# A change to a kernel

A Trainium2 kernel in Tile. Each change is traced through the code before it is run; then its result is given, and at the end why.

## The inputs

From the reference program:

~~~python
D_MODEL = 1024
BATCH = 1
SEQ = 1024
DEPTH = 1
GRID_W = 64
CTX_LEN = 256
S5_WIDTH = 512
S5_GROUP_CH = 16
S5_GROUPS = S5_WIDTH // S5_GROUP_CH
S5_STATE = 64
DT_MIN = 1e-3
DT_MAX = 1e-1
CONV_WIDTH = 512
CONV_K = 3
N_EXPERT_GROUPS = 4
EXPERTS_PER_GROUP = 8
N_EXPERTS = N_EXPERT_GROUPS * EXPERTS_PER_GROUP
EXPERT_FF = 512
TOP_K_IN_GROUP = 2
EXPERT_BLOCK = 128
IN_PROJ_WIDTH = S5_WIDTH + 3 * CONV_WIDTH + 2 * D_MODEL
ALPHA = (2.0 * DEPTH) ** 0.25
BETA = (8.0 * DEPTH) ** -0.25
LN_EPS = 1e-6
POS_BASE = 10000.0
kernel_name = 'hybrid_s5_shortconv_hmoe_prefix_block'
~~~

The reference program's inputs, by name, type and shape:

~~~text
x: float32 [1, 1024, 1024]
c: float32 [1, 1024]
ctx: float32 [1, 256, 1024]
c_ctx: float32 [1024]
w_ada: float32 [1, 1024, 6144]
b_ada: float32 [1, 6144]
w_in: float32 [1, 1024, 4096]
s5_log_dt_f: float32 [1, 32]
s5_a_re_f: float32 [1, 32, 64]
s5_a_im_f: float32 [1, 32, 64]
s5_b_re_f: float32 [1, 32, 64, 16]
s5_b_im_f: float32 [1, 32, 64, 16]
s5_c_re_f: float32 [1, 32, 16, 64]
s5_c_im_f: float32 [1, 32, 16, 64]
s5_log_dt_b: float32 [1, 32]
s5_a_re_b: float32 [1, 32, 64]
s5_a_im_b: float32 [1, 32, 64]
s5_b_re_b: float32 [1, 32, 64, 16]
s5_b_im_b: float32 [1, 32, 64, 16]
s5_c_re_b: float32 [1, 32, 16, 64]
s5_c_im_b: float32 [1, 32, 16, 64]
s5_d: float32 [1, 32, 16]
s5_w_glu_val: float32 [1, 512, 1024]
s5_w_glu_gate: float32 [1, 512, 1024]
conv_w: float32 [1, 3, 512]
conv_w_out: float32 [1, 512, 1024]
w_o: float32 [1, 1024, 1024]
ln1_g: float32 [1, 1024]
ln1_b: float32 [1, 1024]
router_w_group: float32 [1, 1024, 4]
router_b_group: float32 [1, 4]
router_w_expert: float32 [1, 1024, 32]
router_b_expert: float32 [1, 32]
exp_w_gate: float32 [1, 32, 1024, 512]
exp_w_up: float32 [1, 32, 1024, 512]
exp_w_down: float32 [1, 32, 512, 1024]
ln2_g: float32 [1, 1024]
ln2_b: float32 [1, 1024]
~~~

## The kernel

This version passes the check below. Parts that the changes do not touch are left out, as marked.

~~~python
import math
from contextlib import ExitStack
import concourse.bass as bass
import concourse.tile as tile
from concourse import mybir
from concourse.masks import make_identity
from concourse._compat import with_exitstack
F32 = mybir.dt.float32
F32R = mybir.dt.float32r
BF16 = mybir.dt.bfloat16
I32 = mybir.dt.int32
AF = mybir.ActivationFunctionType
ALU = mybir.AluOpType
AX = mybir.AxisListType
PSUM = bass.MemoryType.PSUM
DRAM = bass.MemoryType.DRAM
P = 128
T = 1024
D = 1024
NT = T // P
NK = D // P
NE = 32
FF = 512
NPAIR = 16
CH = 8
NJ = T // CH
NJC = 32
ALPHA = 2.0 ** 0.25
EPS = 1e-6
SLOTS = 128
NB = 8
SHIFT = 64.0
MAGIC = 12582912.0
# ... lines 34 to 41 left out
def block_kernel(ctx: ExitStack, tc: tile.TileContext, I, out):
    nc = tc.nc
    V, S, G, PE = nc.vector, nc.scalar, nc.gpsimd, nc.tensor
    def pool(stack, name, bufs=1, **kw):
        return stack.enter_context(tc.tile_pool(name=name, bufs=bufs, reuse_waits="tile", **kw))
    const = pool(ctx, "const")
    scratch = pool(ctx, "scratch", space=DRAM)
    ld = nc.sync.dma_start
    def dram(name, shape, dtype=F32):
        return scratch.tile(shape, dtype, tag=name, name=name)
    def sb(pl, name, shape, dtype=F32, **kw):
        return pl.tile(shape, dtype, tag=kw.pop("tag", name), name=name, **kw)
# ... lines 54 to 56 left out
    y_d = dram("y_d", [2 * T, D])
# ... lines 58 to 74 left out
    S.activation(sc, sc, AF.Silu)
    def split(hi, lo, src, eng=None):
        S.activation(hi, src, AF.Copy)
        (eng or V).tensor_tensor(lo, src, hi.bitcast(F32), op=ALU.subtract)
    def mm3(ps, a, b, first, last):
        PE.matmul(ps, a[0], b[0], start=first, stop=False)
        PE.matmul(ps, a[0], b[1], start=False, stop=False)
        PE.matmul(ps, a[1], b[0], start=False, stop=last)
    def ln_stats(pl, src):
        st = sb(pl, "st", [P, 2, 6])
        V.bn_stats(st[:, 0, :], src[:, 0:512])
        V.bn_stats(st[:, 1, :], src[:, 512:1024])
        mv = sb(pl, "mv", [P, 2])
        V.bn_aggr(mv, st)
        ve = sb(pl, "ve", [P, 1])
        V.tensor_scalar(ve, mv[:, 1:2], EPS, None, op0=ALU.add)
        rs = sb(pl, "rs", [P, 1])
        G.tensor_tensor(rs, ve, neghalf, op=ALU.pow)
        return mv[:, 0:1], rs
# ... lines 94 to 109 left out
    st1 = ExitStack()
    rawp = pool(st1, "raw", 2)
    lp = pool(st1, "ln", 2)
    wup = pool(st1, "wu")
    ps1 = pool(st1, "ps1", space=PSUM)
    def prep_small(sp):
        sh = [P, 2, NPAIR]
        def t(name):
            return sb(sp, name, sh, bufs=1)
        sa = sb(sp, "sa", [P, 6, NPAIR], bufs=1)
        S.dma_start(sa, I["s5_a"])
        sbm = sb(sp, "sbm", [P, 4, NPAIR, 16], bufs=1)
        S.dma_start(sbm, I["s5_b"])
        are, aim = sa[:, 0:2, :], sa[:, 2:4, :]
        dt, th, kk, mag, sn, cs, t1, t2 = (t(n) for n in ("dt", "th", "kk", "mag", "sn", "cs", "t1", "t2"))
        ki = sb(sp, "ki", sh, I32, bufs=1)
        def exp_to(o, x):
            V.tensor_scalar(x, x, 88.0, -87.0, op0=ALU.min, op1=ALU.max)
            V.tensor_scalar(kk, x, LOG2E, MAGIC, op0=ALU.mult, op1=ALU.add)
            V.tensor_scalar(kk, kk, MAGIC, None, op0=ALU.subtract)
            V.scalar_tensor_tensor(t1, kk, -LN2_HI, x, op0=ALU.mult, op1=ALU.add)
            V.scalar_tensor_tensor(t1, kk, -LN2_LO, t1, op0=ALU.mult, op1=ALU.add)
            V.tensor_scalar(ki, kk, 127.0, None, op0=ALU.add)
            V.tensor_scalar(ki, ki, 23, None, op0=ALU.logical_shift_left)
            V.tensor_scalar(o, t1, 1.0 / 5040, None, op0=ALU.mult)
            for n in (720, 120, 24, 6, 2, 1):
                V.scalar_tensor_tensor(o, o, 1.0 / n, t1, op0=ALU.add, op1=ALU.mult)
            V.scalar_tensor_tensor(o, o, 1.0, ki.bitcast(F32), op0=ALU.add, op1=ALU.mult)
# ... lines 138 to 141 left out
        V.tensor_scalar(kk, th, INV2PI, MAGIC, op0=ALU.mult, op1=ALU.add)
        V.tensor_scalar(kk, kk, MAGIC, None, op0=ALU.subtract)
        for c in (C1, C2, C3):
            V.scalar_tensor_tensor(th, kk, -c, th, op0=ALU.mult, op1=ALU.add)
        V.tensor_scalar(th, th, 0.5, None, op0=ALU.mult)
# ... lines 147 to 149 left out
        for n in range(5, 0, -1):
            sg = -1.0 if n % 2 else 1.0
            V.scalar_tensor_tensor(sn, sn, sg / math.factorial(2 * n + 1), t2, op0=ALU.add, op1=ALU.mult)
            V.scalar_tensor_tensor(cs, cs, sg / math.factorial(2 * n), t2, op0=ALU.add, op1=ALU.mult)
        V.scalar_tensor_tensor(t1, sn, 1.0, th, op0=ALU.add, op1=ALU.mult)
        V.tensor_scalar(cs, cs, 1.0, None, op0=ALU.add)
        V.scalar_tensor_tensor(sn, t1, 2.0, cs, op0=ALU.mult, op1=ALU.mult)
# ... lines 157 to 192 left out
        def bro(ap):
            return ap.unsqueeze(3).to_broadcast([P, 2, NPAIR, 16])
        bre, bim = sbm[:, 0:2], sbm[:, 2:4]
        V.tensor_tensor(bb[:, 0], bro(fr), bre, op=ALU.mult)
        V.tensor_tensor(b1, bro(fi), bim, op=ALU.mult)
        V.tensor_sub(bb[:, 0], bb[:, 0], b1)
        V.tensor_tensor(bb[:, 1], bro(fr), bim, op=ALU.mult)
        V.tensor_tensor(b1, bro(fi), bre, op=ALU.mult)
# ... lines 201 to 207 left out
    def ada_piece(n):
        w = sb(rawp, "raw", [P, NK, 256])
        ld(w, I["w_ada"][n])
        return w
    mt_ps = sb(ps1, "mt", [P, 16, 2])
    def mod_out(q):
        V.scalar_tensor_tensor(modT[:, q, :], mt_ps[:, q, :], 0.0 if q < 8 else 1.0,
                               bT[:, q:q + 1].to_broadcast([P, 2]), op0=ALU.add, op1=ALU.add)
    for x, n in enumerate((0, 4, 1, 5, 2, 6, 3, 7)):
        w = ada_piece(n)
        if x % 3 != 2:
# ... lines 219 to 221 left out
            mrow = sb(lp, "mrow", [2, 256])
            S.activation(mrow, pm, AF.Copy)
            for q in (2 * n, 2 * n + 1):
                PE.transpose(mt_ps[:, q, :], mrow[:, (q - 2 * n) * P:(q - 2 * n + 1) * P], ident[0:2, 0:2])
        else:
            acc = sb(lp, "acc", [P, 2, 256])
            for v in range(2):
# ... lines 229 to 231 left out
            for q in (2 * n, 2 * n + 1):
                for v in range(2):
                    PE.matmul(mt_ps[:, q, v:v + 1], acc[:, v, (q - 2 * n) * P:(q - 2 * n + 1) * P], ones, start=True, stop=True)
        for q in (2 * n, 2 * n + 1):
            mod_out(q)
# ... lines 237 to 240 left out
    def ln_tile(src, off, pos):
        xt = sb(lp, "xt", [P, D])
        ld(xt, src)
        if pos is not None:
            pp = sb(ps1, "tp", [P, 512], bufs=3)
            PE.matmul(pp, sel[:, pos, :], cemb, start=True, stop=True)
            G.tensor_tensor(xt[:, 0:512], xt[:, 0:512], posr, op=ALU.add)
            V.tensor_add(xt[:, 512:1024], xt[:, 512:1024], pp)
# ... lines 249 to 251 left out
        V.tensor_scalar(xn, xt, mu, rs, op0=ALU.subtract, op1=ALU.mult)
        which = 0 if pos is not None else 1
        for q in range(2):
            pt = sb(ps1, "tp", [P, 4, P], bufs=3)
# ... lines 256 to 259 left out
            for z in range(4):
                k = 4 * q + z
                S.activation(tm[:, z, :], pt[:, z, :], AF.Identity,
                             scale=modT[:, 8 + k, which:which + 1], bias=modT[:, k, which:which + 1])
            a, b = hh[:, 4 * q:4 * q + 4, off:off + P], hl[:, 4 * q:4 * q + 4, off:off + P]
            V.tensor_copy(a, tm)
            (G if q else V).tensor_tensor(b, tm, a.bitcast(F32), op=ALU.subtract)
    CO = T - 2 * P
    for j in range(2):
# ... lines 269 to 271 left out
    for i in range(2):
        w = sb(rawp, "raw", [P, 4, 512])
        ld(w, I["w_u"][i])
        for z in range(2):
            split(wuh[:, 4 * i + 2 * z:4 * i + 2 * z + 2], wul[:, 4 * i + 2 * z:4 * i + 2 * z + 2], w[:, 2 * z:2 * z + 2], G)
    for m in range(4):
        pu = sb(ps1, "pu", [P, 512], bufs=2)
        for k in range(NK):
            mm3(pu[:, 0:256], (wuh[:, k, m * P:(m + 1) * P], wul[:, k, m * P:(m + 1) * P]),
                (hh[:, k, CO:T], hl[:, k, CO:T]), k == 0, k == NK - 1)
        ut = sb(lp, "ut", [P, 256], bufs=1)
        S.activation(ut, pu[:, 0:256], AF.Copy)
        ucj = sb(wup, "ucj", [NJC, 8, CH, 16])
        for q in range(2):
# ... lines 286 to 292 left out
        for z in range(8):
            PE.transpose(pt[:, z * NJC:(z + 1) * NJC], ucj[:, z].rearrange("p s c -> p (s c)"), ident[0:NJC, 0:NJC])
        split(uch[:, 8 * m:8 * m + 8], ucl[:, 8 * m:8 * m + 8], pt[:, 0:256].rearrange("p (a b) -> p a b", a=8))
    for i in range(NT):
        ln_tile(I["x"][i], i * P, i)
        pu = sb(ps1, "pu", [P, 512], bufs=2)
        for k in range(NK):
            mm3(pu, (hh[:, k, i * P:(i + 1) * P], hl[:, k, i * P:(i + 1) * P]), (wuh[:, k, :], wul[:, k, :]), k == 0, k == NK - 1)
        S.activation(uj[:, :, i, :], pu.rearrange("p (g c) -> p g c", c=16), AF.Copy)
    st1.close()
    gp = ExitStack()
# ... lines 304 to 307 left out
    def gemm_unit(u):
        w = sb(rawq, "raw", [P, NK, P])
        ld(w, I["w_r"][u])
        wh, wl = sb(wq, "wh", [P, NK, P], F32R), sb(wq, "wl", [P, NK, P], F32R)
        split(wh, wl, w, G)
        pg = [sb(ps2, f"g{n}", [P, 512], bufs=2) for n in range(2)]
        for n in range(2):
            for k in range(NK):
                mm3(pg[n], (wh[:, k, :], wl[:, k, :]), (hh[:, k, n * 512:(n + 1) * 512], hl[:, k, n * 512:(n + 1) * 512]),
                    k == 0, k == NK - 1)
        return pg
    def merge_unit(u):
        pg = gemm_unit(12 + u)
        for n in range(2):
            sg = sb(sgp, "sg", [P, 512])
            S.activation(sg, pg[n], AF.Sigmoid)
            S.dma_start(sig_d[u, :, n * 512:(n + 1) * 512], sg)
    pp = ExitStack()
    sp = pool(pp, "prep")
# ... lines 327 to 334 left out
    QN = 4
    full = [P, QN, CH, 16]
    def cmul(eng, n, q, tab, d, lo, a, b, c_, d_, op_re, op_im):
        sl = slice(QN * q, QN * q + QN)
        def pw(r):
            return tab[:, d, r, sl, lo:lo + CH].unsqueeze(3).to_broadcast(full)
        def mt(ap):
            return ap[:, sl].unsqueeze(2).to_broadcast(full)
        re, im, x, y = (sb(sp, f"c{n}{z}", full) for z in "rixy")
        eng.tensor_tensor(re, pw(0), mt(a), op=ALU.mult)
# ... lines 345 to 348 left out
        eng.tensor_tensor(im, im, y, op=op_im)
        return re, im
    def store(dst, hi, lo):
        for n, s_ in enumerate((hi, lo)):
            ld(dst(n), s_.bitcast(F32))
    def prep_v(q, d):
        tab, lo = (pd, 1) if d == 0 else (pa, 0)
        br, bi = bb[:, 0, d], bb[:, 1, d]
        vv = cmul(V, 0, q, tab, d, lo, br, bi, bi, br, ALU.subtract, ALU.add)
        for r in range(2):
            pt = sb(ps2, "t", [P, 4, P], bufs=4)
            for z in range(4):
                PE.transpose(pt[:, z, :], vv[r][:, z].rearrange("p a b -> p (a b)"), ident)
            svh, svl = sb(sp, "svh", [P, 8, 64], F32R, bufs=2), sb(sp, "svl", [P, 8, 64], F32R, bufs=2)
            split(svh, svl, pt.rearrange("p z (g n) -> p (z g) n", g=2))
            dr = (2 * d + r) * 64
            store(lambda n: w_d[n, 8 * q:8 * q + 8, :, dr:dr + 64].rearrange("g s n -> s g n"), svh, svl)
    def prep_r(q):
        kk = sb(sp, "kk", [32, QN, 17, 16])
        sl = slice(QN * q, QN * q + QN)
        bps = []
        for d in range(2):
# ... lines 371 to 376 left out
        for z in range(QN):
            for n, (d, r) in enumerate(((0, 0), (0, 1), (1, 0), (1, 1))):
                PE.matmul(k0[:, z, :], bps[d][:, r, z, :], (scm[:, d] if r == 0 else ncim[:, d])[:, QN * q + z, :],
                          start=(n == 0), stop=(n == 3))
        dd = sb(sp, "dd", [32, QN, 16])
# ... lines 382 to 384 left out
        for d in range(2):
            tab, lo = (pa, 1) if d == 0 else (pd, 0)
            cr, ci, ni = scm[:, d], scm[:, 2 + d], ncim[:, d]
            rr = cmul(G if d else V, d, q, tab, d, lo, cr, ci, ni, cr, ALU.subtract, ALU.subtract)
            pk = sb(ps2, "t", [P, 4, P], bufs=4)
            for z in range(4):
                for r in range(2):
                    PE.matmul(pk[0:32, z, :], bps[d][:, r, z, :],
                              rr[r][:, z].rearrange("p a b -> p (a b)"), start=(r == 0), stop=(r == 1))
            dst = kk[:, :, 9:17, :] if d == 0 else kk[:, :, 0:8, :]
            S.activation(dst, pk[0:32].rearrange("p a (t c) -> p a t c", t=CH), AF.Copy)
            for r in range(2):
                rh, rl = (sb(sp, f"r{x}", [P, QN, P], F32R, bufs=2) for x in "hl")
                split(rh, rl, rr[r].rearrange("p q a b -> p q (a b)"), G if r else V)
                store(lambda n: r_d[n, sl, :, 2 * d + r, :].rearrange("q p t -> p q t"), rh, rl)
        kh, kl = (sb(sp, f"k{x}", [32, QN, 272], F32R) for x in "hl")
        split(kh, kl, kk.rearrange("p q t c -> p q (t c)"))
        store(lambda n: k_d[n, sl].rearrange("q p x -> p q x"), kh, kl)
    def prep_m():
        for s in range(CH):
            for n in range(2):
                ld(w_d[n, :, s * 16:(s + 1) * 16, 256:384],
                   k_d[n].rearrange("q (h c) x -> (q h) c x", h=2)[:, :, (8 - s) * 16:(16 - s) * 16])
# ... lines 408 to 417 left out
    def s5_in(pr):
# ... lines 419 to 426 left out
        uh, ul = sb(s5w, "uh", [P, 2, P], F32R), sb(s5w, "ul", [P, 2, P], F32R)
        split(uh, ul, pt[:, 0:256].rearrange("p (a b) -> p a b", a=2))
        vj = sb(s5w, "vj", [P, 4, 2, 64])
        vjc = sb(s5w, "vjc", [NJC, 4, 2, 64])
        for h in range(2):
            g = 2 * pr + h
            pv = sb(ps2, "t", [P, 512], bufs=4)
            mm3(pv[:, 0:384], (uh[:, h, :], ul[:, h, :]), (wh[:, h, :], wl[:, h, :]), True, True)
            S.activation(vj[:, :, h, :], pv[:, 0:256].rearrange("p (a b) -> p a b", a=4), AF.Copy)
            V.tensor_copy(uj[:, g].rearrange("p s c -> p (s c)"), pv[:, 256:384])
            pc = sb(ps2, "t", [P, 512], bufs=4)
            mm3(pc[0:NJC, 0:256], (uch[:, g, :], ucl[:, g, :]), (wh[:, h, 0:256], wl[:, h, 0:256]), True, True)
            V.tensor_copy(vjc[:, :, h, :], pc[0:NJC, 0:256].rearrange("p (a b) -> p a b", a=4))
        pv = sb(ps2, "t", [P, 4, P], bufs=4)
# ... lines 441 to 444 left out
        for d in range(2):
            for src, dst, n in ((pv, vs, NJ), (pc, vc, NJC)):
                s_ = src[:, 2 * d:2 * d + 2, :]
                o_ = dst[:, 1:n + 1, :].rearrange("p j (d r q) -> p d r q j", d=2, r=2)[:, d, :, pr, :]
                if n == NJ:
                    S.activation(o_, s_ if d == 0 else s_[:, :, ::-1], AF.Copy)
                else:
                    V.tensor_copy(o_, s_ if d == 0 else s_[:, :, ::-1])
    def scan_step(buf, i):
        cur = buf[:, i, :].rearrange("p (d r q) -> p d r q", d=2, r=2)
        new = buf[:, i + 1, :].rearrange("p (d r q) -> p d r q", d=2, r=2)
        a = sb(s5w, "sa1", [P, 2, 2, NPAIR], bufs=2)
        b = sb(s5w, "sa2", [P, 2, 2, NPAIR], bufs=2)
        V.tensor_tensor(a, cur, ca, op=ALU.mult)
        V.tensor_tensor(b, cur[:, :, ::-1, :], cb, op=ALU.mult)
        V.tensor_tensor(new, new, a, op=ALU.add)
        V.tensor_tensor(new, new, b, op=ALU.add)
    def conv_unit(m):
        z = sb(cvp, "z", [P, T])
        pg = gemm_unit(m)
        for n in range(2):
            S.activation(z[:, n * 512:(n + 1) * 512], pg[n], AF.Copy)
        pg = gemm_unit(8 + m)
        v = sb(cvp, "v", [P, T])
# ... lines 469 to 471 left out
        w0, w1, w2 = (cw[:, q, m:m + 1] for q in range(3))
        S.activation(ac, v, AF.Copy, scale=w1)
        L = T - P
        V.scalar_tensor_tensor(ac[:, P:T], v[:, 0:L], w0, ac[:, P:T], op0=ALU.mult, op1=ALU.add)
        V.scalar_tensor_tensor(ac[:, 0:L], v[:, P:T], w2, ac[:, 0:L], op0=ALU.mult, op1=ALU.add)
        def edge(t_, t0):
            return t_[:, t0 * P:(t0 + 1) * P].rearrange("p (r j) -> p r j", j=8)
        a0, a7, v0, v7 = edge(ac, 0), edge(ac, 7), edge(v, 0), edge(v, 7)
        V.scalar_tensor_tensor(a0[:, :, 1:8], v7[:, :, 0:7], w0, a0[:, :, 1:8], op0=ALU.mult, op1=ALU.add)
        V.scalar_tensor_tensor(a7[:, :, 0:7], v0[:, :, 1:8], w2, a7[:, :, 0:7], op0=ALU.mult, op1=ALU.add)
        pg = gemm_unit(4 + m)
        for n in range(2):
            vb = sb(sgp, "sg", [P, 512])
            V.tensor_mul(vb, pg[n], ac[:, n * 512:(n + 1) * 512])
            S.dma_start(vb_d[m, :, n * 512:(n + 1) * 512], vb)
# ... lines 487 to 514 left out
    def readout(pr):
        r = rpad[pr % 2]
        for h in range(2):
            s_ = slice(64 * h, 64 * h + 64)
            for n in range(2):
                ld(r[s_, n, :, h * P:(h + 1) * P].bitcast(F32), r_d[n, pr, s_])
        sh_, sl_ = sb(rp, "ssh", [P, 4, P], F32R), sb(rp, "ssl", [P, 4, P], F32R)
        for d in range(2):
            src = vs[:, 0:NJ, :].rearrange("p j (d r q) -> p d r q j", d=2, r=2)[:, d, :, pr, :]
            if d == 1:
                src = src[:, :, ::-1]
            split(sh_[:, 2 * d:2 * d + 2], sl_[:, 2 * d:2 * d + 2], src, G)
        py = sb(ps2, "t", [P, 512], bufs=4)[:, 0:256]
        for dr in range(4):
            mm3(py, (sh_[:, dr, :], sl_[:, dr, :]), (r[:, 0, dr, :], r[:, 1, dr, :]), dr == 0, dr == 3)
        yv = uj[:, 2 * pr:2 * pr + 2].rearrange("p g s c -> p (g s c)")
        V.tensor_add(yv, yv, py)
    for m in range(4):
        conv_unit(m)
# ... lines 534 to 545 left out
    for m in range(4):
        for q in range(2):
            pt = sb(ps3, "tp", [P, 4, P], bufs=2)
            for z in range(4):
                PE.transpose(pt[:, z, :], ys[:, m, 4 * q + z, :], ident)
            split(yh[:, m, q * 512:(q + 1) * 512], yl[:, m, q * 512:(q + 1) * 512], pt.rearrange("p a b -> p (a b)"))
    ph3.close()
    mid.close()
    late = pool(ctx, "late")
    g2 = sb(late, "g2b", [P, D])
    lg = sb(late, "lg", [P, NT, 36])
    tbs = sb(late, "tbs", [P, NE, NB, 4], I32)
    nbi = sb(late, "nbi", [P, NE], I32)
    nbm = sb(late, "nbm", [P, 1], I32)
    mg = ExitStack()
# ... lines 561 to 566 left out
    ps4 = pool(ph4, "ps4", space=PSUM)
    fill = sb(gt, "fill", [P, NE * NB, 4], I32, bufs=1)
    G.memset(fill, -1)
    G.memset(fill[:, :, 2:4], 0)
    ld(tab_d, fill.rearrange("p a b -> p (a b)"))
    def ada_rest(q):
        w = sb(gt, "aw", [P, NK, 256], bufs=1)
        ld(w, I["w_ada"][8 + q])
        acc = sb(gt, "acc", [P, 256])
        V.tensor_scalar(acc, w[:, 0, :], sc[:, 0, 0:1], None, op0=ALU.mult)
        for k in range(1, NK):
            V.scalar_tensor_tensor(acc, w[:, k, :], sc[:, k, 0:1], acc, op0=ALU.mult, op1=ALU.add)
        pb = sb(ps4, "ab", [1, 256])
        PE.matmul(pb, ones, acc, start=True, stop=True)
        br, mr = sb(gt, "br", [1, 256]), sb(gt, "mr", [1, 256])
        ld(br, I["b_ada"][0:1, 2048 + q * 256:2048 + (q + 1) * 256])
        V.tensor_add(mr, pb, br)
        ld(mod_d[q // 4:q // 4 + 1, (q % 4) * 256:(q % 4 + 1) * 256], mr)
    vh, vl = sb(vp, "vh", [P, 4, T], F32R), sb(vp, "vl", [P, 4, T], F32R)
    for m in range(4):
        vb = sb(gt, "vb", [P, T])
        ld(vb, vb_d[m])
        split(vh[:, m], vl[:, m], vb, G)
    for m in range(NK):
        ws = []
        for x, nm in enumerate(("w_val", "w_gate", "w_cout")):
            w = sb(gw, "gr", [P, 4, P], bufs=3)
            ld(w, I[nm][m])
            a, b = sb(gw, f"wh{x}", [P, 4, P], F32R), sb(gw, f"wl{x}", [P, 4, P], F32R)
            split(a, b, w, G)
            ws.append((a, b))
        for n in range(2):
            c = slice(n * 512, (n + 1) * 512)
            sga, sgb = sb(gt, "sga", [P, 512]), sb(gt, "sgb", [P, 512])
            ld(sga, sig_d[m, :, c])
            ld(sgb, sig_d[8 + m, :, c])
            po, pv, pg = (sb(ps4, t_, [P, 512], bufs=2) for t_ in ("po", "pv", "pg"))
            for ps_, (a, b), (rh, rl) in ((po, ws[2], (vh, vl)), (pg, ws[1], (yh, yl)), (pv, ws[0], (yh, yl))):
                for k in range(4):
                    mm3(ps_, (a[:, k, :], b[:, k, :]), (rh[:, k, c], rl[:, k, c]), k == 0, k == 3)
            sgm = sb(gt, "sgm", [P, 512])
            S.activation(sgm, pg, AF.Sigmoid)
            G.tensor_tensor(sgm, sgm, sga, op=ALU.mult)
            V.tensor_mul(sgb, po, sgb)
            V.tensor_mul(sga, pv, sgm)
            V.tensor_add(sga, sga, sgb)
            split(mh[:, m, c], ml[:, m, c], sga)
        ada_rest(2 * m)
        ada_rest(2 * m + 1)
    ph4.close()
    yo.close()
    POOL_LO = (5,)
    ph5 = ExitStack()
    op = pool(ph5, "wo", side="right")
    o2 = pool(ph5, "o2", 2, side="right")
    q1 = pool(ph5, "rq", side="right")
    ps5 = pool(ph5, "ps5", space=PSUM)
    woh, wol = sb(op, "woh", [P, NK, D], F32R), sb(op, "wol", [P, NK, D], F32R)
    for i in range(NK):
        w = sb(o2, "ow", [P, D])
        ld(w, I["w_o"][i])
        split(woh[:, i], wol[:, i], w, G if i % 2 else V)
    bc = {}
    for n, nm in enumerate(("g1", "sh2", "sc2")):
        bc[nm] = sb(op, nm, [P, D])
        ld(bc[nm], mod_d[n].partition_broadcast(P))
    V.tensor_scalar(bc["sc2"], bc["sc2"], 1.0, None, op0=ALU.add)
    ld(g2, mod_d[3].partition_broadcast(P))
    l1g, l1b = sb(op, "l1g", [P, D]), sb(op, "l1b", [P, D])
    ld(l1g, I["ln1_g"].partition_broadcast(P))
    ld(l1b, I["ln1_b"].partition_broadcast(P))
    rw = sb(op, "rw", [P, NK, 36])
    ld(rw, I["w_rt"])
    rb = sb(op, "rb", [P, 36])
    ld(rb, I["b_rt"].partition_broadcast(P))
    ii = sb(q1, "ii", [P, P], I32)
    G.iota(ii, [[1, P]], base=0, channel_multiplier=0)
    iota = sb(q1, "iota", [P, P])
    V.tensor_copy(iota, ii)
    i64 = sb(q1, "i64", [P, 8])
    V.tensor_scalar(i64, iota[:, 0:8], -SHIFT, None, op0=ALU.add)
    ent = sb(q1, "ent", [P, NT, 2, 4], I32)
    G.memset(ent, 0)
    G.iota(ent[:, :, :, 0], [[P, NT], [0, 2]], base=0, channel_multiplier=1)
    G.iota(ent[:, :, :, 1], [[P, NT], [T, 2]], base=0, channel_multiplier=1)
    pid = sb(q1, "pid", [P, 1], I32)
    G.iota(pid, [[0, 1]], base=0, channel_multiplier=1)
    pidf = sb(q1, "pidf", [P, 1])
    V.tensor_copy(pidf, pid)
    lt = sb(q1, "lt", [P, P], BF16)
    V.tensor_scalar(lt, iota, pidf, None, op0=ALU.is_gt)
    onb = sb(q1, "onb", [P, P], BF16)
    V.memset(onb, 1.0)
    mb = sb(q1, "mb", [P, NT, NE], BF16)
    slot = sb(q1, "slot", [P, NT, 2], I32)
    tab_rows = tab_d.rearrange("s (r f) -> (s r) f", f=4)
    def route(i0, n):
        def t(name, *w):
            full_ = sb(q1, name, [P, 4] + list(w))
            return full_[:, 0:n]
        def bro(ap, w):
            return ap.to_broadcast([P, n, w])
        def first_max(vals, w, mx, oh, tmp, idx):
            io = i64[:, 0:w].unsqueeze(1).to_broadcast([P, n, w])
            V.tensor_reduce(mx, vals, axis=AX.X, op=ALU.max)
            V.tensor_tensor(tmp, vals, bro(mx, w), op=ALU.is_equal)
            V.scalar_tensor_tensor(tmp, tmp, -SHIFT, io, op0=ALU.mult, op1=ALU.add)
            V.tensor_reduce(idx, tmp, axis=AX.X, op=ALU.min)
            V.tensor_scalar(idx, idx, SHIFT, None, op0=ALU.add)
            V.tensor_tensor(oh, io, bro(idx, w), op=ALU.is_equal)
        ts = slice(i0, i0 + n)
        gl, el = lg[:, ts, 0:4], lg[:, ts, 4:36]
        gm, gi, go, gt_ = t("gm", 1), t("gi", 1), t("go", 4), t("gt", 4)
        first_max(gl, 4, gm, go, gt_, gi)
        ge, gs = t("ge", 4), t("gs", 1)
        V.tensor_tensor(ge, gl, bro(gm, 4), op=ALU.subtract)
# ... lines 683 to 687 left out
        V.tensor_reduce(em, es, axis=AX.X, op=ALU.max)
        V.tensor_tensor(ep, es, bro(em, 8), op=ALU.subtract)
        S.activation(ep, ep, AF.Exp)
        V.tensor_reduce(gs, ge, axis=AX.X, op=ALU.add)
        V.reciprocal(gs, gs)
        V.tensor_reduce(sm, ep, axis=AX.X, op=ALU.add)
        V.reciprocal(sm, sm)
        V.tensor_tensor(ep, ep, bro(sm, 8), op=ALU.mult)
# ... lines 696 to 700 left out
        k2 = t("k2", 2, 32)
        for x, o_ in enumerate((o1, o2_)):
            V.tensor_tensor(k2[:, :, x].rearrange("p n (g e) -> p n g e", g=4), go.unsqueeze(3).to_broadcast([P, n, 4, 8]),
                            o_.unsqueeze(2).to_broadcast([P, n, 4, 8]), op=ALU.mult)
        V.tensor_tensor(mb[:, ts], k2[:, :, 0], k2[:, :, 1], op=ALU.add)
        pr = sb(ps5, "rt", [P, NT, NE])
        for i in range(n):
            PE.matmul(pr[:, i, :], lt, mb[:, i0 + i, :], start=True, stop=(i0 + i == 0))
            for j in range(i0 + i):
                PE.matmul(pr[:, i, :], onb, mb[:, j, :], start=False, stop=(j == i0 + i - 1))
        ws = t("ws", 1)
        V.tensor_add(ws, m1, m2)
        V.reciprocal(ws, ws)
        V.tensor_mul(ws, ws, gs)
        wv = ent.bitcast(F32)
        for x, m_ in enumerate((m1, m2)):
            V.tensor_mul(wv[:, ts, x, 2:3], m_, ws)
        g64, bs, ps_, bk = t("g64", 1), t("bs", 2), t("ps", 2), t("bk", 2)
        V.tensor_scalar(g64, gi, 64.0, 72.0 * SHIFT, op0=ALU.mult, op1=ALU.add)
        V.scalar_tensor_tensor(bs, id2, 8.0, bro(g64, 2), op0=ALU.mult, op1=ALU.add)
        V.tensor_tensor(k2, k2, pr[:, 0:n].unsqueeze(2).to_broadcast([P, n, 2, NE]), op=ALU.mult)
        V.tensor_reduce(ps_, k2, axis=AX.X, op=ALU.add)
        V.tensor_scalar(bk, ps_, 1.0 / SLOTS, -63.5 / SLOTS, op0=ALU.mult, op1=ALU.add)
        V.tensor_scalar(bk, bk, MAGIC, None, op0=ALU.add)
        V.tensor_scalar(bk, bk, MAGIC, None, op0=ALU.subtract)
        V.scalar_tensor_tensor(bs, ps_, float(NE * NB), bs, op0=ALU.mult, op1=ALU.add)
        V.scalar_tensor_tensor(slot[:, ts], bk, 1.0 - SLOTS * NE * NB, bs, op0=ALU.mult, op1=ALU.add)
        for i in range(i0, i0 + n):
            for x in range(2):
                G.indirect_dma_start(out=tab_rows, out_offset=bass.IndirectOffsetOnAxis(ap=slot[:, i, x:x + 1], axis=0),
                                     in_=ent[:, i, x, :], in_offset=None, bounds_check=SLOTS * NE * NB - 1, oob_is_err=False)
    def affine(dst, src, mu, rs, gain, bias, eng):
        V.scalar_tensor_tensor(dst, src, mu, gain, op0=ALU.subtract, op1=ALU.mult)
        if eng is V:
            V.scalar_tensor_tensor(dst, dst, rs, bias, op0=ALU.mult, op1=ALU.add)
        else:
            S.activation(dst, dst, AF.Copy, scale=rs)
            G.tensor_tensor(dst, dst, bias, op=ALU.add)
    for i in range(NT):
        eng = G if i < NT - 1 else V
        xa = sb(o2, "xa", [P, D])
        ld(xa, xs_d[i])
        pm = [sb(ps5, f"pm{n}", [P, 512], bufs=2) for n in range(2)]
        for k in range(NK):
            for n in range(2):
                mm3(pm[n], (mh[:, k, i * P:(i + 1) * P], ml[:, k, i * P:(i + 1) * P]),
                    (woh[:, k, n * 512:(n + 1) * 512], wol[:, k, n * 512:(n + 1) * 512]), k == 0, k == NK - 1)
        tt = sb(o2, "tt", [P, D], bufs=1)
        for n in range(2):
            c = slice(n * 512, (n + 1) * 512)
            V.tensor_mul(tt[:, c], pm[n], bc["g1"][:, c])
            V.scalar_tensor_tensor(tt[:, c], xa[:, c], ALPHA, tt[:, c], op0=ALU.mult, op1=ALU.add)
        mu, rs = ln_stats(o2, tt)
        x1 = sb(o2, "x1", [P, D])
        affine(x1, tt, mu, rs, l1g, l1b, eng)
        ld(x1_d[i], x1)
        mu, rs = ln_stats(o2, x1)
        h2 = sb(o2, "h2", [P, D])
        affine(h2, x1, mu, rs, bc["sc2"], bc["sh2"], eng)
        ld(h2_d[i * P:(i + 1) * P, :], h2)
        ht = sb(o2, "ht", [P, NK, P], bufs=1)
        for q in range(2):
            pt = sb(ps5, "tp", [P, 4, P], bufs=2)
            for z in range(4):
                PE.transpose(pt[:, z, :], h2[:, (4 * q + z) * P:(4 * q + z + 1) * P], ident)
            S.activation(ht[:, 4 * q:4 * q + 4], pt, AF.Copy)
        pl = sb(ps5, "pl", [P, 36], bufs=1)
        for k in range(NK):
            PE.matmul(pl, ht[:, k, :], rw[:, k, :], start=(k == 0), stop=(k == NK - 1))
        V.tensor_add(lg[:, i, :], pl, rb)
        for a, n in ((0, 4), (4, 3), (7, 1)):
            if i == a + n - 1:
                route(a, n)
    pc = sb(ps5, "rt", [P, NT, NE])
    for i in range(NT):
        PE.matmul(pc[:, 0, :], onb, mb[:, i, :], start=(i == 0), stop=(i == NT - 1))
    V.tensor_scalar(nbi, pc[:, 0, :], 127.0, None, op0=ALU.add)
    V.tensor_scalar(nbi, nbi, 7, None, op0=ALU.logical_shift_right)
    V.tensor_reduce(nbm, nbi, axis=AX.X, op=ALU.max)
    ld(tbs.rearrange("p e b f -> p (e b f)"), tab_d)
    ph5.close()
    mg.close()
    mo = ExitStack()
    psm = pool(mo, "psm", space=PSUM)
    HB, RB = 7, 5
    raw = pool(mo, "mraw", RB)
    hip, lop = pool(mo, "mhi", HB), pool(mo, "mlo", HB)
    xgp = pool(mo, "xg")
    wk = pool(mo, "wk")
    xgs = [sb(xgp, f"xg{i}", [P, D]) for i in range(2)]
    xo = sb(xgp, "xo", [P, D])
    for x in xgs + [xo]:
        G.memset(x, 0.0)
    RAW, SP = {}, {}
    order = []
    for e in range(NE + 1):
        order += [(e, 0), (e, 1), (e - 1, 4), (e - 1, 5), (e, 2), (e, 3)]
    order = [x for x in order if 0 <= x[0] < NE]
    ahead = iter(order)
    def dma_w():
        x = next(ahead, None)
        if x is not None:
            RAW[x] = sb(raw, "raw", [P, 2048])
            ld(RAW[x], I["w_exp"][x[0], x[1]])
    def spl(e, i, refill=True):
        if e < NE:
            a, b = sb(hip, "hi", [P, 2048], F32R), sb(lop, "lo", [P, 2048], F32R)
            split(a, b, RAW.pop((e, i)), G if i in POOL_LO else V)
            SP[e, i] = (a, b)
            if refill:
                dma_w()
    def piece(e, i, k, n):
        w = n * k
        return tuple(t_[:, w:w + n] for t_ in SP[e, i])
    def gather(xg, e, b):
        if e < NE:
            G.indirect_dma_start(out=xg, out_offset=None, in_=h2_d,
                                 in_offset=bass.IndirectOffsetOnAxis(ap=tbs[:, e, b, 0:1], axis=0),
                                 bounds_check=T - 1, oob_is_err=False)
    def xhalf(xg, q, nm="x"):
        xh, xl = sb(wk, f"{nm}h{q}", [P, 4, P], F32R), sb(wk, f"{nm}l{q}", [P, 4, P], F32R)
        pt = sb(psm, "tp", [P, 4, P], bufs=2)
        for z in range(4):
            PE.transpose(pt[:, z, :], xg[:, (4 * q + z) * P:(4 * q + z + 1) * P], ident)
        split(xh, xl, pt)
        return xh, xl
    def half(e, q, xs, pgu):
        for ps_, o in zip(pgu, (0, 1)):
            for z in range(4):
                mm3(ps_, (xs[0][:, z, :], xs[1][:, z, :]), piece(e, 2 * q + o, z, FF), q == 0 and z == 0, q == 1 and z == 3)
    def act(pgu, nm="sg"):
        sg = sb(wk, nm, [P, FF])
        S.activation(sg, pgu[0], AF.Silu)
        V.tensor_mul(sg, sg, pgu[1])
        return sg
    def hsplit(hf, nm="h"):
        a, b = sb(wk, nm + "h", [P, 4, P], F32R), sb(wk, nm + "l", [P, 4, P], F32R)
        pt = sb(psm, "tp", [P, 4, P], bufs=2)
        for k in range(4):
            PE.transpose(pt[:, k, :], hf[:, k * P:(k + 1) * P], ident)
        split(a, b, pt)
        return a, b
    def ybanks():
        return [sb(psm, f"y{n}", [P, 512]) for n in range(2)]
    def down(e, hs):
        py = ybanks()
        for k in range(4):
            w = piece(e, 4 + k // 2, k % 2, D)
            for n in range(2):
                c = slice(n * 512, (n + 1) * 512)
                mm3(py[n], (hs[0][:, k, :], hs[1][:, k, :]), (w[0][:, c], w[1][:, c]), k == 0, k == 3)
        return py
    def emit(py, e, b):
        yt = sb(wk, "yt", [P, D])
        for n in range(2):
            S.activation(yt[:, n * 512:(n + 1) * 512], py[n], AF.Copy, scale=tbs[:, e, b, 2:3].bitcast(F32))
        G.tensor_tensor(yt, yt, g2, op=ALU.mult)
        G.indirect_dma_start(out=y_d, out_offset=bass.IndirectOffsetOnAxis(ap=tbs[:, e, b, 1:2], axis=0),
                             in_=yt, in_offset=None, bounds_check=2 * T - 1, oob_is_err=False)
    def second(e):
        pgu = ybanks()
        for q, xs in enumerate([xhalf(xo, q, "o") for q in range(2)]):
            half(e, q, xs, pgu)
        return act(pgu, "so")
    def third(e):
        emit(down(e, hsplit(sgo, "p")), e, 1)
    def more(e):
        sh = sb(wk, "shift", [P, NB - 2, 4], I32)
        V.tensor_copy(sh, tbs[:, e, 2:NB, :])
        V.tensor_copy(tbs[:, e, 1:NB - 1, :], sh)
        gather(xo, e, 1)
        emit(down(e, hsplit(second(e), "p")), e, 1)
    def load_nb(ap):
        return nc.values_load(ap, min_val=0, max_val=NB)
    ms = ExitStack()
    ms.enter_context(tc.manual_schedule())
    for i in range(RB):
        dma_w()
    gather(xgs[0], 0, 0)
    gather(xgs[1], 1, 0)
    gather(xo, 0, 1)
    sgo = sb(wk, "so", [P, FF])
    spl(0, 0)
    XA = xhalf(xgs[0], 0)
    XB = xhalf(xgs[0], 1)
    spl(0, 1)
    def new_gu():
        return sb(psm, "g", [P, FF], bufs=2), sb(psm, "u", [P, FF], bufs=2)
    GU = new_gu()
    half(0, 0, XA, GU)
    gather(xgs[0], 2, 0)
    spl(0, 2)
    spl(0, 3)
    XL = []
    for e in range(NE):
        nxt = e + 1 < NE
        nb = load_nb(nbi[0:1, e:e + 1])
        if nxt:
            XA = xhalf(xgs[(e + 1) % 2], 0)
        half(e, 1, XB, GU)
        spl(e + 1, 0)
        spl(e + 1, 1)
        sg = act(GU)
        spl(e, 4)
        with tc.If(nb > 1):
            sgo = second(e)
        gather(xo, e + 1, 1)
        if nxt:
            XB = xhalf(xgs[(e + 1) % 2], 1)
            GU = new_gu()
            half(e + 1, 0, XA, GU)
        gather(xgs[(e + 1) % 2], e + 3, 0)
        spl(e, 5)
        hs = hsplit(sg)
        spl(e + 1, 2)
        py = down(e, hs)
        spl(e + 1, 3)
        emit(py, e, 0)
        with tc.If(nb > 1):
            third(e)
    nbx = load_nb(nbm[0:1, :])
    with tc.If(nbx > 2):
        for e in range(NE):
            nb = load_nb(nbi[0:1, e:e + 1])
            with tc.If(nb > 2):
                for i in range(6):
                    RAW[e, i] = sb(raw, "raw", [P, 2048])
                    ld(RAW[e, i], I["w_exp"][e, i])
                    spl(e, i, False)
                with tc.For_i(2, nb, 1):
                    more(e)
    for i in range(4):
        t_ = sb(raw, "raw", [P, 2, D])
        ld(t_, x1_d[2 * i:2 * i + 2].rearrange("t p d -> p t d"))
        XL.append(t_)
    ms.close()
    l2 = sb(raw, "raw", [P, 2, D])
    ld(l2[:, 0], I["ln2_g"].partition_broadcast(P))
    ld(l2[:, 1], I["ln2_b"].partition_broadcast(P))
    yv = y_d.rearrange("(k t p) d -> t p k d", k=2, p=P)
    for i in range(NT):
        yt = sb(hip, "hi", [P, 2, D])
        ld(yt, yv[i])
        xa = XL[i // 2][:, i % 2]
        V.scalar_tensor_tensor(xa, xa, ALPHA, yt[:, 0], op0=ALU.mult, op1=ALU.add)
        V.tensor_add(xa, xa, yt[:, 1])
        mu, rs = ln_stats(wk, xa)
        affine(xa, xa, mu, rs, l2[:, 0], l2[:, 1], G if i % 2 == 0 and i < 6 else V)
        S.dma_start(out[i], xa)
    mo.close()
def _layout(inputs):
    import numpy as np
    f = {k: np.asarray(v) for k, v in inputs.items()}
    c = np.ascontiguousarray
    o = {}
    o["x"] = c(f["x"][0].reshape(NJ, CH, D).transpose(1, 0, 2))
    o["ctx"] = c(f["ctx"][0].reshape(NJC, CH, D).transpose(1, 0, 2).reshape(2, P, D))
    o["cvec"] = c(np.stack([f["c"][0].reshape(NK, P), f["c_ctx"].reshape(NK, P)], -1).transpose(1, 0, 2))
    o["w_ada"] = c(f["w_ada"][0].reshape(NK, P, 24, 256).transpose(2, 1, 0, 3))
    o["b_ada"] = c(f["b_ada"])
    o["b_adaT"] = c(f["b_ada"][0, :2048].reshape(16, P).T)
    w = f["w_in"][0]
    o["w_u"] = c(w[:, :512].reshape(2, 4, P, 512).transpose(0, 2, 1, 3))
    o["w_r"] = c(w[:, 512:].reshape(NK, P, 28, P).transpose(2, 1, 0, 3))
    def hn(a):
        return a.reshape((NPAIR, P) + a.shape[2:]).swapaxes(0, 1)
    a = []
    for nm in ("s5_a_re", "s5_a_im"):
        a += [hn(f[f"{nm}_{d}"][0]) for d in "fb"]
    a += [hn(np.repeat(f[f"s5_log_dt_{d}"][0][:, None], 64, 1)) for d in "fb"]
    o["s5_a"] = c(np.stack(a, 1))
    o["s5_b"] = c(np.stack([hn(f[f"s5_b_{r}_{d}"][0]) for r in ("re", "im") for d in "fb"], 1))
    o["s5_c"] = c(np.stack([hn(f[f"s5_c_{r}_{d}"][0].transpose(0, 2, 1)) for r in ("re", "im") for d in "fb"], 1))
    o["s5_d"] = c(f["s5_d"][0].reshape(NPAIR, 32).T)
    o["conv_w"] = c(f["conv_w"][0].reshape(3, 4, P).transpose(2, 0, 1))
    for n, k in (("w_val", "s5_w_glu_val"), ("w_gate", "s5_w_glu_gate"), ("w_cout", "conv_w_out")):
        o[n] = c(f[k][0].reshape(4, P, NK, P).transpose(2, 1, 0, 3))
    o["w_o"] = c(f["w_o"][0].reshape(NK, P, D))
    for n in ("ln1_g", "ln1_b", "ln2_g", "ln2_b"):
        o[n] = c(f[n][0])
    o["w_rt"] = c(np.concatenate([f["router_w_group"][0], f["router_w_expert"][0]], 1).reshape(NK, P, 36).transpose(1, 0, 2))
    o["b_rt"] = c(np.concatenate([f["router_b_group"][0], f["router_b_expert"][0]]))
    ex = np.empty((NE, 6, P, 2048), f["exp_w_gate"].dtype)
    for x, n in enumerate(("exp_w_gate", "exp_w_up")):
        ex[:, x:4:2] = f[n][0].reshape(NE, 2, 4, P, FF).transpose(0, 1, 3, 2, 4).reshape(NE, 2, P, 2048)
    ex[:, 4:6] = f["exp_w_down"][0].reshape(NE, 2, 2, P, D).transpose(0, 1, 3, 2, 4).reshape(NE, 2, P, 2048)
    o["w_exp"] = ex
    q = D // 4
    omega = (1.0 / (np.float32(10000.0) ** (np.arange(q, dtype=np.float32) / np.float32(q)))).astype(np.float32)
    r = np.arange(16, dtype=np.float32)[:, None] * omega
    cl = np.arange(64, dtype=np.float32)[:, None] * omega
# ... lines 992 to 997 left out
    o["eye"] = np.concatenate([np.eye(16, dtype=np.float32)] * 2)
    return o
def _build(nc, arrays):
    I = {n: nc.dram_tensor(f"in_{n}", a.shape, mybir.dt.from_np(a.dtype), kind="ExternalInput").ap()
         for n, a in arrays.items()}
    out = nc.dram_tensor("out_0", (NT, P, D), F32, kind="ExternalOutput").ap()
    with tile.TileContext(nc) as tc:
        block_kernel(tc, I, out)
def kernel(**inputs):
    import numpy as np
    import concourse.bacc as _bacc
    from concourse.bass_utils import run_bass_kernel_spmd as _run
    arrays = _layout(inputs)
    nc = _bacc.Bacc("TRN2", target_bir_lowering=False, num_devices=1)
    _build(nc, arrays)
    r = _run(nc, [{f"in_{n}": a for n, a in arrays.items()}], core_ids=[0])
    o = r.results[0]["out_0"]
    return np.ascontiguousarray(o.transpose(1, 0, 2)).reshape(1, T, D)
~~~

## The check

Each version is built for the chip and then run in the instruction-level simulator with its race detector on. The run must end, and the outputs must be finite and agree with the reference within bounds. A version can fail by a data race, a semaphore race, a deadlock, NaN or inf, wrong values, a read of memory that it has not written, or a refusal by the build. The simulator fills memory that was never written with NaN and refuses most reads of bytes that still belong to an earlier tile. Tile gives a tile its slot at its first write; tiles of one tag take their slots in the order in which the code first writes them, while other ready work may be reordered; a deadlock over slots is found when the kernel is built.

## Change 1, to the kernel above

~~~diff
--- before.py
+++ after.py
@@ -615,7 +615,7 @@
         ada_rest(2 * m + 1)
     ph4.close()
     yo.close()
-    POOL_LO = (5,)
+    POOL_LO = ((1, 1), (3, 1), (4, 1), (5, 1))
     ph5 = ExitStack()
     op = pool(ph5, "wo", side="right")
     o2 = pool(ph5, "o2", 2, side="right")
@@ -782,7 +782,7 @@
     mg.close()
     mo = ExitStack()
     psm = pool(mo, "psm", space=PSUM)
-    HB, RB = 7, 5
+    HB, RB = 14, 5
     raw = pool(mo, "mraw", RB)
     hip, lop = pool(mo, "mhi", HB), pool(mo, "mlo", HB)
     xgp = pool(mo, "xg")
@@ -802,16 +802,20 @@
         if x is not None:
             RAW[x] = sb(raw, "raw", [P, 2048])
             ld(RAW[x], I["w_exp"][x[0], x[1]])
-    def spl(e, i, refill=True):
-        if e < NE:
-            a, b = sb(hip, "hi", [P, 2048], F32R), sb(lop, "lo", [P, 2048], F32R)
-            split(a, b, RAW.pop((e, i)), G if i in POOL_LO else V)
-            SP[e, i] = (a, b)
+    def spl(e, i, parts=(0, 1), refill=True):
+        if e >= NE:
+            return
+        for n in parts:
+            a, b = sb(hip, "hi", [P, D], F32R), sb(lop, "lo", [P, D], F32R)
+            split(a, b, RAW[e, i][:, n * D:(n + 1) * D], G if (i, n) in POOL_LO else V)
+            SP[e, i, n] = (a, b)
+        if 1 in parts:
+            del RAW[e, i]
             if refill:
                 dma_w()
     def piece(e, i, k, n):
-        w = n * k
-        return tuple(t_[:, w:w + n] for t_ in SP[e, i])
+        z, w = n * k // D, n * k % D
+        return tuple(t_[:, w:w + n] for t_ in SP[e, i, z])
     def gather(xg, e, b):
         if e < NE:
             G.indirect_dma_start(out=xg, out_offset=None, in_=h2_d,
@@ -824,10 +828,12 @@
             PE.transpose(pt[:, z, :], xg[:, (4 * q + z) * P:(4 * q + z + 1) * P], ident)
         split(xh, xl, pt)
         return xh, xl
+    def part(e, q, o, xs, ps_):
+        for z in range(4):
+            mm3(ps_, (xs[0][:, z, :], xs[1][:, z, :]), piece(e, 2 * q + o, z, FF), q == 0 and z == 0, q == 1 and z == 3)
     def half(e, q, xs, pgu):
-        for ps_, o in zip(pgu, (0, 1)):
-            for z in range(4):
-                mm3(ps_, (xs[0][:, z, :], xs[1][:, z, :]), piece(e, 2 * q + o, z, FF), q == 0 and z == 0, q == 1 and z == 3)
+        for o in range(2):
+            part(e, q, o, xs, pgu[o])
     def act(pgu, nm="sg"):
         sg = sb(wk, nm, [P, FF])
         S.activation(sg, pgu[0], AF.Silu)
@@ -840,38 +846,36 @@
             PE.transpose(pt[:, k, :], hf[:, k * P:(k + 1) * P], ident)
         split(a, b, pt)
         return a, b
-    def ybanks():
-        return [sb(psm, f"y{n}", [P, 512]) for n in range(2)]
-    def down(e, hs):
-        py = ybanks()
+    def down(e, hs, py):
         for k in range(4):
             w = piece(e, 4 + k // 2, k % 2, D)
             for n in range(2):
                 c = slice(n * 512, (n + 1) * 512)
                 mm3(py[n], (hs[0][:, k, :], hs[1][:, k, :]), (w[0][:, c], w[1][:, c]), k == 0, k == 3)
-        return py
     def emit(py, e, b):
         yt = sb(wk, "yt", [P, D])
         for n in range(2):
-            S.activation(yt[:, n * 512:(n + 1) * 512], py[n], AF.Copy, scale=tbs[:, e, b, 2:3].bitcast(F32))
-        G.tensor_tensor(yt, yt, g2, op=ALU.mult)
+            c = slice(n * 512, (n + 1) * 512)
+            V.scalar_tensor_tensor(yt[:, c], py[n], tbs[:, e, b, 2:3].bitcast(F32), g2[:, c], op0=ALU.mult, op1=ALU.mult)
         G.indirect_dma_start(out=y_d, out_offset=bass.IndirectOffsetOnAxis(ap=tbs[:, e, b, 1:2], axis=0),
                              in_=yt, in_offset=None, bounds_check=2 * T - 1, oob_is_err=False)
     def second(e):
-        pgu = ybanks()
         for q, xs in enumerate([xhalf(xo, q, "o") for q in range(2)]):
-            half(e, q, xs, pgu)
-        return act(pgu, "so")
-    def third(e):
-        emit(down(e, hsplit(sgo, "p")), e, 1)
+            half(e, q, xs, ybank)
+        return act(ybank, "so")
+    def third(e, sgo, banks):
+        down(e, hsplit(sgo), banks)
+        emit(banks, e, 1)
     def more(e):
         sh = sb(wk, "shift", [P, NB - 2, 4], I32)
         V.tensor_copy(sh, tbs[:, e, 2:NB, :])
         V.tensor_copy(tbs[:, e, 1:NB - 1, :], sh)
         gather(xo, e, 1)
-        emit(down(e, hsplit(second(e), "p")), e, 1)
+        third(e, second(e), GU[0])
     def load_nb(ap):
         return nc.values_load(ap, min_val=0, max_val=NB)
+    GU = [[sb(psm, f"{x}{i}", [P, FF]) for x in "gu"] for i in range(2)]
+    ybank = [sb(psm, f"y{n}", [P, 512]) for n in range(2)]
     ms = ExitStack()
     ms.enter_context(tc.manual_schedule())
     for i in range(RB):
@@ -879,15 +883,12 @@
     gather(xgs[0], 0, 0)
     gather(xgs[1], 1, 0)
     gather(xo, 0, 1)
-    sgo = sb(wk, "so", [P, FF])
     spl(0, 0)
     XA = xhalf(xgs[0], 0)
     XB = xhalf(xgs[0], 1)
     spl(0, 1)
-    def new_gu():
-        return sb(psm, "g", [P, FF], bufs=2), sb(psm, "u", [P, FF], bufs=2)
-    GU = new_gu()
-    half(0, 0, XA, GU)
+    half(0, 0, XA, GU[0])
+    XA = xhalf(xgs[1], 0)
     gather(xgs[0], 2, 0)
     spl(0, 2)
     spl(0, 3)
@@ -895,29 +896,31 @@
     for e in range(NE):
         nxt = e + 1 < NE
         nb = load_nb(nbi[0:1, e:e + 1])
-        if nxt:
-            XA = xhalf(xgs[(e + 1) % 2], 0)
-        half(e, 1, XB, GU)
+        gu_, gn = GU[e % 2], GU[(e + 1) % 2]
+        half(e, 1, XB, gu_)
         spl(e + 1, 0)
-        spl(e + 1, 1)
-        sg = act(GU)
-        spl(e, 4)
         with tc.If(nb > 1):
             sgo = second(e)
+        sg = act(gu_)
         gather(xo, e + 1, 1)
+        spl(e + 1, 1)
+        if nxt:
+            part(e + 1, 0, 0, XA, gn[0])
+        hs = hsplit(sg)
+        spl(e, 4)
         if nxt:
             XB = xhalf(xgs[(e + 1) % 2], 1)
-            GU = new_gu()
-            half(e + 1, 0, XA, GU)
-        gather(xgs[(e + 1) % 2], e + 3, 0)
+            gather(xgs[(e + 1) % 2], e + 3, 0)
+            part(e + 1, 0, 1, XA, gn[1])
         spl(e, 5)
-        hs = hsplit(sg)
+        down(e, hs, ybank)
+        if e + 2 < NE:
+            XA = xhalf(xgs[e % 2], 0)
         spl(e + 1, 2)
-        py = down(e, hs)
+        with tc.If(nb > 1):
+            third(e, sgo, gu_)
+        emit(ybank, e, 0)
         spl(e + 1, 3)
-        emit(py, e, 0)
-        with tc.If(nb > 1):
-            third(e)
     nbx = load_nb(nbm[0:1, :])
     with tc.If(nbx > 2):
         for e in range(NE):
@@ -926,7 +929,7 @@
                 for i in range(6):
                     RAW[e, i] = sb(raw, "raw", [P, 2048])
                     ld(RAW[e, i], I["w_exp"][e, i])
-                    spl(e, i, False)
+                    spl(e, i, refill=False)
                 with tc.For_i(2, nb, 1):
                     more(e)
     for i in range(4):
@@ -939,7 +942,7 @@
     ld(l2[:, 1], I["ln2_b"].partition_broadcast(P))
     yv = y_d.rearrange("(k t p) d -> t p k d", k=2, p=P)
     for i in range(NT):
-        yt = sb(hip, "hi", [P, 2, D])
+        yt = sb(raw, "raw", [P, 2, D])
         ld(yt, yv[i])
         xa = XL[i // 2][:, i % 2]
         V.scalar_tensor_tensor(xa, xa, ALPHA, yt[:, 0], op0=ALU.mult, op1=ALU.add)
~~~

### Trace

1. The diff, hunk by hunk.
   - `POOL_LO` becomes pairs (piece, half); it picks the engine of the low-part subtraction.
   - `HB` goes from 7 to 14; tags `hi` and `lo`.
   - `spl` and `piece`: tiles become [P, 1024], one per half; `RAW` is deleted after the last half.
   - `part` is split out of `half`; the PSUM targets are unchanged.
   - `ybanks` goes; `down`, `second`, `third` and `more` take given banks. `emit` moves to VectorE.
   - `GU` and `ybank` become six fixed PSUM tiles.
   - The prologue and the expert loop are reordered.
   - The overflow loop passes `refill=False` by name.
   - The last loop takes `yt` from pool `raw`, tag `raw`, in place of `hip`.

2. Space. `hi` was 7 × 8 KiB = 56 KiB and is 14 × 4 KiB = 56 KiB; `lo` is the same. PSUM: `g0 u0 g1 u1 y0 y1` make six banks and `tp` with `bufs=2` makes two, eight in all, which is the bank count in the Trainium skill's "PSUM — Partial Sum Buffer". No growth.

3. Indices in `piece`. For gate and up, n = 512: k = 0..3 gives z = 0, 0, 1, 1 and w = 0, 512, 0, 512. For down, n = 1024: k % 2 gives z = 0, 1 and w = 0. These are the same columns as the old 2048-wide slices. `spl(..., refill=False)` leaves `parts` at (0, 1), so both halves exist.

4. Do 14 half slots deadlock in the expert loop? Pieces are written in the order (0,0) (0,1) (0,2) (0,3) (1,0) (1,1) (0,4) (0,5) (1,2) (1,3) (2,0) (2,1) (1,4) (1,5); seven pieces fit.
   - (0,5) replaces (0,0), last read by `second(0)`, which stands earlier in the trip.
   - (1,2) replaces (0,1), and (1,3) replaces (0,2); both are done after `second(0)`.
   - In trip 1, (2,0) replaces (0,3), done in trip 0. (2,1) replaces (0,4), last read by `third(0)` in trip 0.
   - (1,4) replaces (0,5), also done by `third(0)`. (1,5) replaces (1,0) and (2,2) replaces (1,1), both last read by `second(1)`, which now stands before `spl(e + 1, 1)`. (2,3) replaces (1,2), read by `half(1, 1)` and `second(1)`.
   
   The pattern repeats, and at e = 31 the calls with e + 1 = 32 return. The overflow loop needs 12 halves of 14. No cycle here.

5. Raw order. The `ahead` list gives (e,0), (e,1), (e-1,4), (e-1,5), (e,2), (e,3), and `spl` consumes in that order. One `dma_w` follows the second half of each piece, after both halves' reads. Five raw slots suffice in the loop.

6. Fixed PSUM banks. In trip 0 `half(0, 1)` finishes GU[0]; `act(gu_)` reads it; `part(1, 0, ...)` opens GU[1]; `third(0, sgo, gu_)` reuses GU[0] after `act`; trip 1 opens GU[0] again for expert 2 with start true. `ybank` is read by `act(ybank, "so")` before `down` refills it, and `emit(ybank, e, 0)` follows `third`, which does not touch it. Each is a tracked tile, so the order comes from dependencies. `more` uses `ybank` and `GU[0]` after the loop, one after the other.

7. Token halves. The prologue now makes `XA` for expert 1 from `xgs[1]`. In trip e, `XA = xhalf(xgs[e % 2], 0)` serves expert e + 2, and `xgs[e % 2]` received e + 2 in trip e - 1 (for e = 0, in `gather(xgs[0], 2, 0)`). The old `XA` was last read by `part(e + 1, 0, 1, ...)` above it. `gather(..., e + 3, 0)` follows `XB`, the last reader of expert e + 1's rows. In `third`, `hsplit(sgo)` takes over tags `hh` and `hl` after `down(e, hs, ybank)` has read them.

8. `emit` on VectorE: one tensor input `py[n]` in PSUM, `g2` in SBUF, a pointer scalar in SBUF and an SBUF output. The PSUM page's limit of one PSUM tensor input to a VectorE instruction is met. Both halves of `yt` are written before the scatter.

9. `sgo` is written within the first `tc.If(nb > 1)` and read within the second, under the same condition on `nb`. The removed `sgo = sb(wk, "so", ...)` never had a write.

10. The last loop. `yt = sb(raw, "raw", [P, 2, D])` draws on the pool made by `raw = pool(mo, "mraw", RB)` with RB = 5. Which tiles hold those five slots by then?
    - `for i in range(4): t_ = sb(raw, "raw", [P, 2, D])`, each loaded from `x1_d` and kept in `XL`: four slots.
    - `l2 = sb(raw, "raw", [P, 2, D])`, written by two loads: the fifth slot.
    
    `ld(yt, yv[i])` at i = 0 is the first write of a sixth tile, so one of those five must be released first.

11. Can any of the five be released before `yt` for i = 0 is loaded?
    - XL[0] is read and written at i = 0 by `V.scalar_tensor_tensor(xa, xa, ALPHA, yt[:, 0], ...)`, which needs that `yt`, and last by `S.dma_start(out[i], xa)` at i = 1.
    - XL[1], XL[2] and XL[3] are first used at i = 2, 4 and 6, each with its own later `yt`, whose first write comes after that of i = 0.
    - `l2` is read by `affine(xa, xa, mu, rs, l2[:, 0], l2[:, 1], ...)` in every trip up to i = 7, after statistics that need `yt`.
    
    None can be released: the load waits for a slot, and every holder waits for the load. The old `yt` came from `hip`, whose weight tiles were finished, so it met no such cycle.

12. Could a different order free a slot? Tiles of one tag are first written in code order, so `XL`, then `l2`, then `yt` is fixed. The weight tiles ahead of them free their slots, but those slots go to `XL` and `l2`. The count is six live tiles against five slots on every schedule, with or without overflow experts.

13. Weighing. The expert loop's slots, banks and gathers close in steps 4 to 9. The cycle in steps 10 to 12 is certain and independent of the data. The forecast is that the build finds a deadlock over the slots of tag `raw` at the first `yt` of the last loop, before any value is computed.

Verdict before the run: it deadlocks (chance of passing: 3 in 100).

### Result

The version deadlocked.

~~~text
DeadlockException: Deadlock detected!
Tile raw_24503 (needed by I-24504, InstDMACopy from kernel.py::946) is waiting for a slot of tag 'raw' (without tag= or offset=, a tile's tag is its name) of pool 'mraw' (bufs=5); all of that tag's slots are held by raw_24491, raw_24493, raw_24495, raw_24497, raw_24500.
If the tiles on a line above must be live at the same time, raise bufs= for their tag or give some of them another tag.
  line 1015, in kernel: _build(nc, arrays)
  line 1007, in _build: with tile.TileContext(nc) as tc:
~~~

## Trying a fix

Steps 10 to 12 found this fault. raw_24503 is `yt` at i = 0, whose load at line 946 is I-24504. The holders raw_24491, raw_24493, raw_24495 and raw_24497 are the four `XL` tiles and raw_24500 is `l2`, filling bufs=5.

~~~diff
--- before.py
+++ after.py
@@ -943,9 +943,10 @@
     yv = y_d.rearrange("(k t p) d -> t p k d", k=2, p=P)
     for i in range(NT):
-        yt = sb(raw, "raw", [P, 2, D])
-        ld(yt, yv[i])
+        ya, yb = sb(hip, "hi", [P, D]), sb(lop, "lo", [P, D])
+        ld(ya, yv[i, :, 0])
+        ld(yb, yv[i, :, 1])
         xa = XL[i // 2][:, i % 2]
-        V.scalar_tensor_tensor(xa, xa, ALPHA, yt[:, 0], op0=ALU.mult, op1=ALU.add)
-        V.tensor_add(xa, xa, yt[:, 1])
+        V.scalar_tensor_tensor(xa, xa, ALPHA, ya, op0=ALU.mult, op1=ALU.add)
+        V.tensor_add(xa, xa, yb)
         mu, rs = ln_stats(wk, xa)
         affine(xa, xa, mu, rs, l2[:, 0], l2[:, 1], G if i % 2 == 0 and i < 6 else V)
~~~

Each trip takes one [P, 1024] tile of `hi` and one of `lo`; eight trips draw eight of 14 slots each, and the weight halves in them have no later reader. Tag `raw` keeps exactly its five tiles. Both tiles fit the 4 KiB slots, so space does not grow. The remaining risk is a fault in the reordered expert loop that the build error hid; the recount of its slots and banks shows none. Chance of passing: 85 in 100.

The patched version passed the check.

The run confirms that five `raw` slots suffice once the rows of `y_d` go elsewhere, and that the reordered expert loop passes this check; the patched version was not run on a chip. The patch cures the fault for the check. It gives up one line of the change, the move of `yt` to `raw`, and one load per trip becomes two.

## Why change 1 failed

The rule, printed in the check and in the message, is that a tag has `bufs` slots, that a tile gets its slot at its first write, and that a deadlock over slots is found at build. A sixth tile is no fault by itself; it is one here because each holder's last use waits for the new tile or for a tile of that tag that is first written after it.

Before the change `yt` was a [P, 2, D] tile of tag `hi`, whose seven slots held only weight tiles with no reader left, so its load waited for nothing that waited for it.

On a chip. The build stops while the instructions are being ordered, so no program exists and nothing reaches a chip.

The trace in hindsight. The forecast of a deadlock was right, and steps 10 to 12 decided it. Step 9 holds as well: the tile of the removed `sgo = sb(wk, "so", ...)` never had a write, since `act(pgu, "so")` made and wrote a separate tile of the same tag.

The patched version keeps the same expert loop and passed, so the slot order traced in step 4 met no deadlock there.

To carry over. When a tile is added to a tag or moved to one, count the tiles of that tag still live at its first write against `bufs`. If they fill every slot, check that at least one holder can finish without the new tile and without any tile of that tag first written after it.
